# A change to a kernel

A Trainium2 kernel in raw Bass. Each change is traced through the code before it is run; then its result is given, and at the end why.

## The inputs

From the reference program:

~~~python
D_MODEL = 1024
BATCH = 1
SEQ = 512
DEPTH = 2
DEC_BATCH = 1
DEC_SEQ = 256
PAST_LEN = 128
HEAD_DIM = 64
N_ATT_HEADS = 8
N_KV_HEADS = 2
ATT_WIDTH = N_ATT_HEADS * HEAD_DIM
KV_WIDTH = N_KV_HEADS * HEAD_DIM
WINDOW = 128
BLOCK = 128
ROT_DIM = HEAD_DIM // 4
ROPE_THETA = 500000.0
MLSTM_WIDTH = D_MODEL - ATT_WIDTH
N_MLSTM_HEADS = 4
MLSTM_HEAD_DIM = MLSTM_WIDTH // N_MLSTM_HEADS
CHUNK = 128
CONV_WIDTH = 3
MIX_WIDTH = ATT_WIDTH + MLSTM_WIDTH
OFF_AQ = 0
OFF_AK = OFF_AQ + ATT_WIDTH
OFF_AV = OFF_AK + KV_WIDTH
OFF_MQ = OFF_AV + KV_WIDTH
OFF_MK = OFF_MQ + MLSTM_WIDTH
OFF_MV = OFF_MK + MLSTM_WIDTH
OFF_MO = OFF_MV + MLSTM_WIDTH
OFF_G = OFF_MO + MLSTM_WIDTH
N_GATE_COLS = 4 * N_MLSTM_HEADS
IN_WIDTH = OFF_G + N_GATE_COLS
N_MEM = 256
N_X_HEADS = 4
X_HEAD_DIM = D_MODEL // N_X_HEADS
N_EXPERTS = 16
N_GROUPS = 4
EXPERTS_PER_GROUP = N_EXPERTS // N_GROUPS
TOP_K = 2
D_FF_EXPERT = 512
MOE_BLOCK = 128
ALPHA = (2.0 * DEPTH) ** 0.25
BETA = (8.0 * DEPTH) ** -0.25
~~~

The reference program's inputs, by name, type and shape:

~~~text
x_prompt: float32 [1, 512, 1024]
x_sample: float32 [1, 256, 1024]
mem_prompt: float32 [1, 256, 1024]
mem_sample: float32 [1, 256, 1024]
w_in: float32 [2, 1024, 2832]
gate_bias: float32 [2, 16]
conv_w: float32 [2, 3, 1024]
conv_b: float32 [2, 1024]
attn_sink: float32 [2, 8]
attn_norm_g: float32 [2, 512]
mlstm_norm_g: float32 [2, 512]
w_out: float32 [2, 1024, 1024]
ln1_g: float32 [2, 1024]
ln1_b: float32 [2, 1024]
wq_mem: float32 [2, 1024, 1024]
wkv_mem: float32 [2, 1024, 2048]
wo_mem: float32 [2, 1024, 1024]
ln2_g: float32 [2, 1024]
ln2_b: float32 [2, 1024]
router_w: float32 [1024, 16]
router_bias: float32 [16]
w_gate: float32 [2, 16, 1024, 512]
w_up: float32 [2, 16, 1024, 512]
w_down: float32 [2, 16, 512, 1024]
ln3_g: float32 [2, 1024]
ln3_b: float32 [2, 1024]
~~~

## The kernel

This version passes the check below. Parts that the changes do not touch are left out, as marked.

~~~python
from contextlib import ExitStack
from collections import namedtuple
import numpy as np
import concourse.bass as bass
from concourse import mybir
F32 = mybir.dt.float32
F32R = mybir.dt.float32r
I32 = mybir.dt.int32
U32 = mybir.dt.uint32
ALU = mybir.AluOpType
ACT = mybir.ActivationFunctionType
AX = mybir.AxisListType
P = 128
DEPTH = 2
D = 1024
# ... lines 16 to 18 left out
NC = T // P
CHUNKS = tuple(n // P for n in SEQS)
BASE = (0, CHUNKS[0])
SEQ_OF = tuple(s for s in range(2) for _ in range(CHUNKS[s]))
# ... lines 23 to 26 left out
ATT = NH * HD
# ... lines 28 to 40 left out
NE = 16
# ... lines 42 to 44 left out
BLOCKS = (2 * T - NE) // P + NE
# ... lines 46 to 53 left out
C_ID, C_STRICT, C_ONES, C_MASK = 0, 128, 256, 384
# ... lines 55 to 160 left out
NSPREAD = 3
# ... lines 162 to 280 left out
def build_program(nc, x_prompt, x_sample, memory, w_kvg, w_in, gate_bias, conv_w, conv_b, attn_sink,
# ... lines 282 to 288 left out
    with ExitStack() as ctx:
        def sb(name, cols, dt=F32):
            return ctx.enter_context(nc.sbuf_tensor(name, [P, cols], dt))
        def sem(name):
            s = ctx.enter_context(nc.semaphore(name))
            return s
# ... lines 295 to 301 left out
        x_t, x_parts = sb_both("x", NC * D)
# ... lines 303 to 306 left out
        y_t, y_parts = sb_both("mixed", NC * D)
# ... lines 308 to 312 left out
        gmix = sb("mixer_norm_gains", D)
# ... lines 314 to 322 left out
        st = sb("small", 120)
        block_tokens = sb("block_tokens", ID_COLS)
        ident = cst[:, C_ID:C_ID + P]
# ... lines 326 to 380 left out
        lng = z[:, 0:D]
        lnb = z[:, D:2 * D]
# ... lines 383 to 407 left out
        gw = y_t[:, NC * D - ATT:NC * D - ATT + 2 * NC]
        y_ids = y_t[:, NC * D - ATT + 2 * NC:NC * D - ATT + 4 * NC].bitcast(I32)
        tokens = rrow[:, 0:NC * ID_COLS].rearrange("p (c n) -> p c n", c=NC)
        early = [mix[:, 12800:13824], z[:, 2048:3072], y_t[:, 3584:4608], y_t[:, 4608:5632], xb]
# ... lines 412 to 417 stand in the diff
        pick = [y_t[:, 2560 + c * P:2560 + c * P + P] for c in range(NC)]
        first_x = y_t[:, 3584:4608]
        slot_numbers = y_t[:, 3328:3456]
        def late(c):
            return mix[:, (c - NSPREAD) * D:(c - NSPREAD) * D + D]
        gathered = [sem(f"outputs_gathered{i}") for i in range(len(early))]
        gathered_late = {c: sem(f"late_outputs_gathered{c}") for c in range(NSPREAD, NC)}
        def gathers_into(layer, i):
            n = len(early)
            return 16 * (layer * len(range(i % n, len(early_rows), n)) + i // n + 1)
# ... lines 428 to 440 left out
        combined = sem("lower_outputs_combined")
        zeros_stored = sem("zeros_stored")
        out_stored = sem("out_stored")
# ... lines 444 to 472 left out
        mask_ready = sem("expert_mask_ready")
        tokens_loaded = sem("token_numbers_loaded")
        slots_ready = sem("slots_ready")
        ids_ready = sem("block_experts_ready")
# ... lines 477 to 482 stand in the diff
        x_left_ready = sem("last_chunk_left_half_ready")
        scattered = sem("slots_scattered")
        x_saved = sem("x_rows_saved")
        mem_hi = sem("memory_high_part_ready")
# ... lines 487 to 489 left out
        ln_gained = sem("layer_output_times_gain")
        ln_scaled = sem("layer_output_scaled")
        x_out = sem("layer_output_ready")
        experts = [ExpertSems(*(sem(f"{name}_{layer}") for name in ExpertSems._fields)) for layer in range(DEPTH)]
# ... lines 494 to 499 left out
        def bank_of(key):
            return banks[TILES[now[0]][key][0]]
# ... lines 502 to 523 left out
        with nc.Block() as block:
            @block.sync
            def _(sp):
# ... lines 527 to 541 left out
                for l in range(DEPTH):
                    now[0] = l
                    moe = experts[l]
                    for name, _ in UNITS[SLOTS:]:
# ... lines 546 to 561 left out
                        if name in ZERO_FILLS and l == 0:
# ... lines 563 to 568 left out
                            b0 = n * ZERO_FILLS.index(name)
# ... lines 570 to 596 left out
                    if l < DEPTH - 1:
                        sp.dma_start(kvg_raw, by_k(w_kvg[l + 1])).then_inc(kvg_loaded, 16)
                    sp.wait_ge(ids_ready, 1 * l + 1)
                    n_blocks = sp.value_load(r_nbi[0:1, 0:1], min_val=NE, max_val=BLOCKS)
                    with sp.Fori(1, n_blocks) as b:
# ... lines 602 to 614 left out
                    if l < DEPTH - 1:
                        now[0] = l + 1
                        sp.wait_ge(moe.g_filled, n_blocks + 1)
                        load_half(sp, l + 1, "q0")
                        sp.wait_ge(moe.u_filled, n_blocks + 1)
                        load_half(sp, l + 1, "q1")
                        for c in range(NC):
                            sp.wait_ge(x_out, 6 * l + c + 1)
                            sp.dma_start(x_home[c * P:(c + 1) * P, :], x[:, c, :]).then_inc(x_kept, 16)
                            if c == 2:
                                sp.wait_ge(moe.y_filled, 2 * n_blocks + 1)
                                load_half(sp, l + 1, "mk0")
                        now[0] = l
                    if l == DEPTH - 1:
                        for c in range(NC):
                            out = (y_prompt, y_sample)[SEQ_OF[c]]
                            sp.wait_ge(x_out, 6 * l + c + 1)
                            sp.dma_start(out[0].rearrange("(c p) d -> c p d", p=P)[c - BASE[SEQ_OF[c]]], x[:, c, :]).then_inc(out_stored, 16)
            @block.gpsimd
            def _(pool):
                for l in range(DEPTH):
                    now[0] = l
                    moe = experts[l]
                    tile_filled(pool, ("kvg", NC - 1))
                    nc.gpsimd.memset(va[:, :, :, MD:MD + 1], 1.0).then_inc(ones_made, 1)
# ... lines 640 to 668 left out
                    n_blocks = pool.value_load(r_nbi[0:1, 0:1], min_val=NE, max_val=BLOCKS)
                    load_tokens(slice(1, 2))
                    pool.wait_ge(x_saved, 96 * l + 16 * NC)
                    def next_block(b, at):
                        pool.wait_ge(moe.ids_loaded, 16 * b + 16)
                        pool.sem_inc(moe.gather_turn, 1)
                        gather_block()
                        pool.wait_ge(moe.x_loaded, 16 * b + 16)
                        pool.sem_inc(moe.gather_turn, 1)
                        load_tokens(at)
                    for c in range(NC):
                        if c:
                            pool.wait_ge(moe.xT_filled, 2 * c + 2)
                        next_block(c, slice(c + 2, c + 3))
# ... lines 683 to 685 left out
                    with pool.Fori(NC, n_blocks - 1) as b:
# ... lines 687 to 693 left out
                    pool.wait_ge(moe.y_stored, 32 * n_blocks)
                    pool.sem_inc(moe.all_stored, 1)
                    pool.wait_ge(moe.all_stored, 1)
                    for i, (c, a) in enumerate(early_rows):
                        if i >= len(early):
                            pool.wait_ge(combined, 9 * l + i - len(early) + 1)
                        ids = (y_ids, r_stored_ids)[a]
                        gather_outputs(early[i % len(early)], ids[:, c:c + 1], gathered[i % len(early)])
                    pool.wait_ge(moe.y_stored, 32 * n_blocks + 32)
                    pool.sem_inc(moe.all_stored, 1)
                    pool.wait_ge(moe.all_stored, 2)
                    for c in range(NSPREAD, NC):
                        gather_outputs(late(c), y_ids[:, NC + c:NC + c + 1], gathered_late[c])
                    if l == DEPTH - 1:
                        pool.wait_ge(ln_rows_loaded[2], 32 * l + 32)
                        for c in range(NC - 1):
                            pool.wait_ge(ln_scaled, c + 1)
                            nc.gpsimd.tensor_tensor(x[:, c, :], x[:, c, :], lnb, ALU.add).then_inc(x_out, 1)
            @block.scalar
            def _(act):
                for l in range(DEPTH):
# ... lines 715 to 725 left out
                    def rstd(out, var, n, scale, eps):
                        step(nc.scalar.activation(out, var, ACT.Ln, bias=eps, scale=scale))
                        return nc.scalar.activation(out, out, ACT.Exp, scale=-0.5)
                    def drain_copy(key, out, cols, parts=P):
                        tile_filled(act, key)
                        nc.scalar.activation(out, bank_of(key)[0:parts, 0:cols], ACT.Copy).then_inc(drain_sem(key), 1)
                        tile_drained(act, key)
                    act.preload_act_table_set("natural_log_exp_and_others")
                    def load_rows(layer):
                        for dst, src in ((gbias[:, :], gate_bias), (sink[:, :], attn_sink), (gmix[:, 0:ATT], attn_norm_g),
                                         (gmix[:, ATT:D], mlstm_norm_g)):
                            act.dma_start(dst, src[layer].partition_broadcast(P)).then_inc(rows_loaded, 16)
                    def drain_q(c):
                        tile_filled(act, ("q", c))
                        nc.scalar.activation(y[:, c, 0:ATT].rearrange("p (j t d) -> p t j d", j=GRP, t=NKV),
                                             bank_of(("q", c))[:, :].rearrange("p (t j d) -> p t j d", j=GRP, t=NKV),
                                             ACT.Copy).then_inc(drain_sem(("q", c)), 1)
                        tile_drained(act, ("q", c))
                    def high(key, out, n=4):
                        tile_filled(act, key)
                        nc.scalar.activation(out, bank_of(key)[:, :].rearrange("p (k t) -> p k t", k=n), ACT.Copy).then_inc(turned, 1)
# ... lines 747 to 749 left out
                    def split(name):
                        if name == "kvg":
                            act.wait_ge(kvg_loaded, 16 * now[0] + 16)
                            nc.scalar.activation(kvg_hi, kvg_raw, ACT.Copy).then_inc(w_hi, 1)
                        elif name == "wx3":
                            act.wait_ge(w3_loaded, 32 * now[0] + 32)
                            step(nc.scalar.activation(w3_hi[:, 0:5, :], w3_raw[0], ACT.Copy))
                            nc.scalar.activation(w3_hi[:, 5:8, :], w3_raw[1], ACT.Copy).then_inc(w_hi, 1)
                        else:
                            act.wait_ge(unit_loaded[slot_of(name)], loads_of(name))
                            nc.scalar.activation(half_hi(name), half_raw(name), ACT.Copy).then_inc(w_hi, 1)
# ... lines 761 to 763 left out
                    else:
                        act.wait_ge(x_out, 6 * l)
# ... lines 766 to 785 left out
                    nc.scalar.activation(rows[:, 1, 512:T], bank_of(("gs",))[0:8, 256:512], ACT.Copy).then_inc(drain_sem(("gs",)), 1)
# ... lines 787 to 793 left out
                    for c in range(NC):
                        key = ("qt", c)
                        tile_filled(act, key)
                        nc.scalar.activation(qT[:, :, c * P:(c + 1) * P],
                                             bank_of(key)[:, :].rearrange("p (j t) -> p j t", j=GRP), ACT.Copy).then_inc(drain_sem(key), 1)
                        tile_drained(act, key)
                    act.wait_ge(z_ready, 2 * l + 1)
                    nc.scalar.activation(rows[:, 5, :], rows[:, 5, :], ACT.Exp, scale=-1.0).then_inc(z_ready, 1)
                    act.wait_ge(z_ready, 2 * l + 2)
                    def stream_tile(key):
                        if key[0] == "cv":
# ... lines 805 to 812 left out
                            nc.scalar.activation(esc[:, 0:n], esc[:, 0:n], ACT.Exp, scale=-1.0).then_inc(cv_exp, 1)
                            own(cv_exp)
                        elif key[0] == "v":
                            _, c, h = key
                            tile_filled(act, key)
                            nc.scalar.activation(va[:, c, 2 * h:2 * h + 2, 0:MD],
                                                 bank_of(key)[:, 0:HALF_UNIT].rearrange("p (h d) -> p h d", h=2),
                                                 ACT.Copy).then_inc(drain_sem(key), 1)
                            tile_drained(act, key)
                        else:
                            _, c, h = key
                            o_ = y[:, c, ATT + HALF_UNIT * h:ATT + HALF_UNIT * (h + 1)]
                            act.wait_ge(o_ready, 12 * l + STREAM.index(key) - 27)
                            step(nc.scalar.activation(o_, o_, ACT.Exp, scale=-1.0))
                            step(nc.scalar.activation(o_, o_, ACT.Ln, bias=one))
                            nc.scalar.activation(o_, o_, ACT.Exp, scale=-1.0).then_inc(o_sig, 1)
# ... lines 829 to 836 left out
                    for i in range(13):
                        w = slot_tiles(i)
                        if i:
                            n = keys_of(GROUP_ORDER[i - 1][0])[1] * P
                            for j in range(GRP):
                                key = ("pt", i - 1, j)
                                tile_filled(act, key)
                                nc.scalar.activation(ptb[:, j, 0:n], bank_of(key)[:, 0:n], ACT.Copy).then_inc(drain_sem(key), 1)
# ... lines 845 to 860 left out
                    def drain_turned(key, c, h):
                        tile_filled(act, key)
                        nc.scalar.activation(xT[:, 4 * h:4 * h + 4, c * P:(c + 1) * P],
                                             bank_of(key)[:, :].rearrange("p (k t) -> p k t", k=4), ACT.Copy).then_inc(drain_sem(key), 1)
                        tile_drained(act, key)
                    pairs = []
                    for g in range(10):
                        if g < 8:
                            h, s = ML_GROUPS[g]
                            n = CHUNKS[s]
                            for d in range(2):
                                key = ("rb", g, d)
                                tile_filled(act, key)
                                nc.scalar.activation(rbc[:, d, 0:n * P], bank_of(key)[:, 0:n * P], ACT.Copy).then_inc(drain_sem(key), 1)
# ... lines 875 to 877 left out
                            for sc in range(n):
                                for d in range(2):
# ... lines 880 to 885 left out
                                    nc.scalar.activation(dec[:, len(pairs) % 2, d, 0:(hi - lo) * P], rbc[:, d, lo * P:hi * P], ACT.Exp,
                                                         scale=-1.0, bias=zn[:, col:col + 1]).then_inc(d_exp, 1)
# ... lines 888 to 903 left out
                    def load_ln(i, g_, b_):
                        act.dma_start(lng, g_[l].partition_broadcast(P)).then_inc(ln_rows_loaded[i], 16)
                        act.dma_start(lnb, b_[l].partition_broadcast(P)).then_inc(ln_rows_loaded[i], 16)
# ... lines 907 to 918 left out
                    for h in range(2):
                        nc.scalar.activation(memT_hi[:, 4 * h:4 * h + 4, :], mem_raw[:, 4 * h:4 * h + 4, :], ACT.Copy).then_inc(mem_hi, 1)
# ... lines 921 to 928 left out
                    for q in range(8):
# ... lines 930 to 933 left out
                        for key in QUARTERS[q]:
                            if key[0] == "km":
                                drain_copy(key, km[:, key[1], :], 512)
                            else:
                                tile_filled(act, key)
                                nc.scalar.activation(vm[:, 2 * key[2]:2 * key[2] + 2, 256 * key[1]:256 * key[1] + 256],
                                                     bank_of(key)[:, :].rearrange("p (m n) -> p m n", m=2), ACT.Copy).then_inc(drain_sem(key), 1)
# ... lines 941 to 949 left out
                    def drain_qx(j, s):
                        key = ("qx", j, s)
                        tile_filled(act, key)
                        if s == 0:
                            nc.scalar.activation(qx_seq[0][:, j, :, :], bank_of(key)[:, :].rearrange("p (g t) -> p g t", g=2),
                                                 ACT.Copy).then_inc(drain_sem(key), 1)
                        else:
                            nc.scalar.activation(qx_seq[1][:, j, :], bank_of(key)[:, 0:256], ACT.Copy).then_inc(drain_sem(key), 1)
# ... lines 958 to 970 left out
                    for i in range(12):
# ... lines 972 to 985 left out
                        if i:
# ... lines 987 to 993 left out
                            nc.scalar.activation(xpt[:, 2 * hp:2 * hp + 2, :, (c % 2) * P:(c % 2 + 1) * P],
                                                 bank_of(key)[:, :].rearrange("p (h m t) -> p h m t", h=2, m=MC),
                                                 ACT.Copy).then_inc(drain_sem(key), 1)
# ... lines 997 to 1009 left out
                    nc.scalar.activation(xpt[:, 2 * hp:2 * hp + 2, :, P:2 * P],
                                         bank_of(key)[:, :].rearrange("p (h m t) -> p h m t", h=2, m=MC),
                                         ACT.Copy).then_inc(drain_sem(key), 1)
# ... lines 1013 to 1015 left out
                    def split_part(i, signal, blocks):
                        raw, _, hi = expert_part(i)
                        act.wait_ge(signal, 16 * blocks)
                        nc.scalar.activation(hi, raw, ACT.Copy).then_inc(moe.high_ready, 1)
                    for key in ROUTER_ORDER:
# ... lines 1021 to 1024 left out
                        elif key[0] == "rl":
                            c0, n = ROUTER_PARTS[key[1]]
                            tile_filled(act, key)
                            nc.scalar.activation(r_s[:, c0 * NE:(c0 + n) * NE], bank_of(key)[:, 0:n * NE], ACT.Exp,
                                                 scale=-1.0).then_inc(drain_sem(key), 1)
# ... lines 1030 to 1039 left out
                    if l < DEPTH - 1:
# ... lines 1041 to 1046 left out
                    def block_xT():
                        for h in range(2):
                            nc.scalar.activation(xbT_hi[:, 4 * h:4 * h + 4, :], banks[h][:, :].rearrange("p (k t) -> p k t", k=4),
                                                 ACT.Copy).then_inc(moe.xT_high_ready, 1)
# ... lines 1051 to 1054 left out
                    n_blocks = act.value_load(r_nbi[0:1, 0:1], min_val=NE, max_val=BLOCKS)
                    act.sem_inc(moe.g_ready, 1)
                    act.sem_inc(moe.yl_ready, 1)
                    act.sem_inc(moe.y_stored, 32)
                    by_block = slots_y.rearrange("(b p) d -> b p d", p=P)
                    def expert_block(b, last):
                        y_at = last_yb if last else yb
# ... lines 1062 to 1065 left out
                        nc.scalar.activation(hbT[:, 0:2, :], banks[4][:, 0:256].rearrange("p (k t) -> p k t", k=2), ACT.Copy).then_inc(moe.hTl_ready, 1)
# ... lines 1067 to 1070 left out
                        nc.scalar.activation(hbT[:, 2:4, :], banks[3][:, 256:512].rearrange("p (k t) -> p k t", k=2), ACT.Copy).then_inc(moe.hT_ready, 1)
                        if last:
                            act.wait_ge(spread_turned, l + 1)
                            nc.scalar.activation(spread_t[:, :], banks[0][:, 0:NSPREAD * P], ACT.Copy).then_inc(spread_ready, 1)
                        if not last:
                            split_part(0, moe.ga_loaded, b + 2)
                        elif l < DEPTH - 1:
# ... lines 1078 to 1082 left out
                        nc.scalar.activation(y_at[:, 0:512], banks[5][:, :], ACT.Copy).then_inc(moe.yl_ready, 1)
                        act.wait_ge(moe.yl_ready, b + 2)
# ... lines 1085 to 1089 left out
                        else:
                            act.wait_ge(moe.y_filled, 2 * b + 3)
                            nc.scalar.activation(y_at[:, 512:D], banks[6][:, :], ACT.Copy).then_inc(moe.yr_ready, 1)
                        act.wait_ge(moe.yr_ready, b + 2)
                        act.dma_start(by_block[b, :, 512:D], y_at[:, 512:D]).then_inc(moe.y_stored, 16)
                        if last and l < DEPTH - 1:
# ... lines 1096 to 1098 left out
                    with act.Fori(0, n_blocks - 1) as b:
                        expert_block(b, False)
                    expert_block(n_blocks - 1, True)
                    act.preload_act_table_set("natural_log_exp_and_others")
                    for c in range(NC + 2):
                        if l < DEPTH - 1 and 1 <= c <= NC:
                            now[0] = l + 1
                            for h in range(2):
                                high_x(("xn", c - 1, h), c - 1, h)
                            now[0] = l
# ... lines 1109 to 1117 stand in the diff
                                drain_q(c - 2)
                            if c == NC - 1:
                                split("mk0")
                            now[0] = l
            @block.vector
            def _(dve):
                for l in range(DEPTH):
# ... lines 1125 to 1221 left out
                    def scans(src_a, src_b, op0, op1, out):
                        for lo, n in ((0, 512), (512, 256)):
                            w = slice(lo, lo + n)
                            v.tensor_tensor_scan(r[2][:, w], src_a[:, w], src_b[:, w], 0.0, op0, op1)
                            back = slice(lo + n - 1, lo - 1 if lo else None, -1)
# ... lines 1227 to 1234 left out
                    def tile_finish(i):
                        key = STREAM[i]
                        if key[0] == "cv":
                            _, j, s = key
                            n, lo = SEQS[s], BASE[s] * P
# ... lines 1240 to 1249 left out
                    def stream_tile(key):
# ... lines 1251 to 1266 left out
                        if key[0] == "o":
# ... lines 1268 to 1272 left out
                            dve.sem_inc(o_ready, 1)
# ... lines 1274 to 1575 left out
                    dve.sem_inc(moe.low_ready, 3)
                    dve.sem_inc(moe.h_done, 1)
                    dve.sem_inc(moe.yr_ready, 1)
# ... lines 1579 to 1589 left out
                    step(v.bn_stats(stats[:, 6:12], x[:, 5, 512:D]))
                    v.bn_aggr(st[:, 42:44], stats).then_inc(ln_var, 1)
                    own(ln_var)
                    for h in range(2):
                        xh, w = x[:, 5, 512 * h:512 * h + 512], slice(512 * h, 512 * h + 512)
# ... lines 1595 to 1597 left out
                        v.scalar_tensor_tensor(out=xh, in0=xh, scalar=st[:, 43:44], in1=lnb[:, w], op0=ALU.mult,
# ... lines 1599 to 1646 left out
                    for a, s_ in ((0, sa), (1, sb_)):
                        step(v.tensor_tensor(by_chunk(r_t1, NC), by_chunk(r_slot, NC), s_.unsqueeze(2).broadcast_to([P, NC, NE]), ALU.is_equal))
                        step(v.tensor_tensor(r_t1, r_t1, r_w, ALU.mult))
                        step(v.tensor_reduce(gw[:, a * NC:(a + 1) * NC], by_chunk(r_t1, NC), AX.X, ALU.add))
# ... lines 1651 to 1653 left out
                    step(v.scalar_tensor_tensor(out=r_gw_stored, in0=r_last_slot, scalar=0.0, in1=gw[:, NC:2 * NC],
# ... lines 1655 to 1658 left out
                    for c in range(NSPREAD):
                        v.tensor_scalar(spread_rows[c], slot_numbers, r_last_slot[:, c:c + 1], gw[:, NC + c:NC + c + 1],
                                        ALU.is_equal, ALU.mult).then_inc(spread_made, 1)
                    for c in range(NSPREAD, NC):
                        v.tensor_scalar(late_scale[c], ident, gw[:, NC + c:NC + c + 1], None, ALU.mult).then_inc(spread_made, 1)
                    n_blocks = dve.value_load(r_nbi[0:1, 0:1], min_val=NE, max_val=BLOCKS)
                    if l < DEPTH - 1:
# ... lines 1666 to 1668 left out
                    def add_stored(i):
                        c, a = early_rows[i]
                        w = (gw, r_gw_stored)[a][:, c:c + 1]
                        dve.wait_ge(gathered[i % len(early)], gathers_into(l, i))
                        v.scalar_tensor_tensor(out=x[:, c, :], in0=early[i % len(early)], scalar=w, in1=x[:, c, :],
                                               op0=ALU.mult, op1=ALU.add).then_inc(combined, 1)
                        dve.wait_ge(combined, 9 * l + i + 1)
                    def expert_block(b, last):
# ... lines 1677 to 1682 left out
                            low_block_xT(b + 1)
                            low_part(0, 4 * b + 5)
                            low_part(1, 4 * b + 6)
                        else:
# ... lines 1687 to 1692 stand in the diff
                            now[0] = l
                        if not last:
                            dve.wait_ge(moe.y_stored, 32 * b + 32)
                            dve.wait_ge(moe.y_filled, 2 * b + 3)
                            v.tensor_copy(yb[:, 512:D], banks[6][:, :]).then_inc(moe.yr_ready, 1)
                            low_part(2, 4 * b + 7)
                            low_part(3, 4 * b + 8)
                    with dve.Fori(0, n_blocks - 1) as b:
                        expert_block(b, False)
                    expert_block(n_blocks - 1, True)
                    dve.wait_ge(ln_rows_loaded[2], 32 * l + 32)
                    def combine(c):
                        xc = x[:, c, :]
                        if l == DEPTH - 1:
                            if c >= 2:
                                dve.wait_ge(ln_scaled, c - 1)
                            o = 40 + 2 * (c % 2)
                            stats = st[:, 70:82]
                            for h in range(2):
                                tile_filled(dve, ("sq", c, h))
                                step(v.bn_stats(stats[:, 6 * h:6 * h + 6], bank_of(("sq", c, h))[:, :]))
# ... lines 1714 to 1716 left out
                        if c < NSPREAD:
# ... lines 1718 to 1720 left out
                                tile_filled(dve, ("sp", c, h))
                                v.tensor_tensor(xh, xh, bank_of(("sp", c, h))[:, :], ALU.add).then_inc(drain_sem(("sp", c, h)), 1)
                            for h in range(2):
                                tile_drained(dve, ("sp", c, h))
                            now[0] = l
                        else:
                            dve.wait_ge(gathered_late[c], l * 16 + 16)
                            step(v.scalar_tensor_tensor(out=xc, in0=late(c), scalar=gw[:, NC + c:NC + c + 1],
# ... lines 1729 to 1734 left out
                    def gain_summed(c):
                        o = 40 + 2 * (c % 2)
                        for h in range(2):
                            v.scalar_tensor_tensor(out=x[:, c, 512 * h:512 * h + 512], in0=bank_of(("sq", c, h))[:, :],
# ... lines 1739 to 1744 stand in the diff
                        xc, o = x[:, c, :], 40 + 2 * (c % 2)
                        dve.wait_ge(ln_rstd, 18 * l + 12 + c + 1)
                        v.scalar_tensor_tensor(out=xc, in0=xc, scalar=st[:, o + 1:o + 2], in1=lnb,
                                               op0=ALU.mult, op1=ALU.add).then_inc(x_out, 1)
# ... lines 1749 to 1753 left out
                    if l < DEPTH - 1:
                        for c in range(NC):
# ... lines 1756 to 1764 left out
                            if c + 1 >= NSPREAD and c + 1 < NC:
                                add_stored(c + 4)
# ... lines 1767 to 1772 left out
                        now[0] = l + 1
                        low_weights("mk0")
                        now[0] = l
                    else:
# ... lines 1777 to 1787 stand in the diff
                    now[0] = l
                    moe = experts[l]
                    def take(key):
                        b, use = TILES[now[0]][key]
                        if use:
                            pe.wait_ge(drained[b], use)
                        return banks[b]
                    def done(ins, key):
                        ins.then_inc(filled[TILES[now[0]][key][0]], 1)
                    def unit_ready(name):
                        pe.wait_ge(w_lo, len(SPLITS) * l + SPLITS[name] + 1)
                    def spread_last(name, c):
                        pe.wait_ge(spread_ready, l)
                        for h in range(2):
# ... lines 1802 to 1818 stand in the diff
                                ins = pe.matmul(ps, lhs[i](k), rhs[j](k), start=k == 0 and a == 0, stop=k == ks - 1 and a == 2)
                        return ins
                    def by_token(c, lo):
                        return lambda k: x_hi[:, k, c * P:(c + 1) * P], lo
                    def columns(name, at=0, n=HALF_UNIT):
                        hi, lo = half_hi(name), half_lo(name)
                        return lambda k: hi[:, k, at:at + n], lambda k: lo[:, k, at:at + n]
                    def turn4(key, source):
                        ps = take(key)
                        for k in range(4):
                            ins = pe.transpose(ps[:, k * P:(k + 1) * P], source(k), ident)
                        done(ins, key)
                    def product(key, n, lhs, rhs, ks=KD):
                        ps = take(key)
                        for k in range(ks):
                            ins = pe.matmul(ps[:, 0:n], lhs(k), rhs(k), start=(k == 0), stop=(k == ks - 1))
                        done(ins, key)
                    def turn_x(c):
                        if l:
                            pe.wait_ge(x_out, 6 * l - 6 + c + 1)
# ... lines 1839 to 1842 left out
                    def first_products(c, part):
                        tokens_of = by_token(c, lambda k: x_lo[:, c, k, :])
                        if part == "kvg":
# ... lines 1846 to 1849 left out
                            ps = take(key)
                            done(three(ps[:, 0:KVG], tokens_of, (lambda k: kvg_hi[:, k, :], lambda k: kvg_lo[:, k, :])), key)
                        else:
                            key = ("q", c)
                            ps = take(key)
# ... lines 1855 to 1857 left out
                            done(three(ps[:, HALF_UNIT:512], tokens_of, columns("q1")), key)
# ... lines 1859 to 1872 left out
                    for name, g in (("gi", 0), ("gf", 1)):
                        ps = take((name,))
                        for c in range(4):
                            ins = pe.transpose(ps[0:8, c * P:(c + 1) * P], gate_cols(c, g), ident)
                        done(ins, (name,))
                    ps = take(("gs",))
                    for g in range(2):
                        for c in (4, 5):
                            o = g * 256 + (c - 4) * P
                            ins = pe.transpose(ps[0:8, o:o + P], gate_cols(c, g), ident)
                    done(ins, ("gs",))
                    pe.wait_ge(k_roped, 1 * l + 1)
                    for name, cs in (("kt0", range(0, 4)), ("kt1", range(4, 6))):
                        ps = take((name,))
                        for c in cs:
                            o = (c - cs[0]) * P
                            ins = pe.transpose(ps[:, o:o + P], kv[:, c, 0:P], ident)
                        done(ins, (name,))
# ... lines 1891 to 1894 left out
                    ps = take(("cw",))
                    done(pe.transpose(ps[:, 0:32], z[0:32, 0:P], ident[0:32, 0:32]), ("cw",))
                    def turn_gates():
                        pe.wait_ge(z_ready, 2 * l + 2)
                        ps = take(("zt",))
                        for a, row in ((0, 4), (1, 5)):
                            for c in range(NC):
                                o = a * 48 + c * 8
                                ins = pe.transpose(ps[:, o:o + 8], rows[:, row, c * P:(c + 1) * P], ident[0:8, 0:8])
                        done(ins, ("zt",))
                    def stream_tile(key):
                        ps = take(key)
                        if key[0] == "cv":
# ... lines 1908 to 1910 left out
                            lo, n, c0 = BASE[s] * P, SEQS[s], BASE[s]
# ... lines 1912 to 1914 left out
                            done(three(out, columns(name, j % 2 * P, P), tokens_of), key)
                        else:
# ... lines 1917 to 1919 left out
                            done(three(ps[:, 0:HALF_UNIT], by_token(c, lambda k: x_lo[:, c, k, :]), columns(name)), key)
                    tile_drained(pe, ("qt", NC - 1))
                    tile_drained(pe, ("kt1",))
                    for i in range(13):
                        w = slot_tiles(i)
                        def turn_probs(j):
# ... lines 1926 to 1928 left out
                            ps = take(key)
                            for k in range(nb):
                                ins = pe.transpose(ps[:, k * P:(k + 1) * P], probs[:, j, k * P:(k + 1) * P], ident)
                            done(ins, key)
                        if i < 12:
                            c, n = GROUP_ORDER[i]
                            k0, nb, _ = keys_of(c)
                            hp = slice(n * HD, (n + 1) * HD)
                            for j in range(GRP):
                                key = ("sc", i, j)
                                ps = take(key)
# ... lines 1940 to 1989 left out
                            tile_drained(pe, ("st", gg, n - 1))
# ... lines 1991 to 1999 left out
                    for key in OUT_ORDER:
                        if key[0] == "yt":
                            c = key[1]
                            pe.wait_ge(y_ml, 8 * l + (7 if SEQ_OF[c] == 0 else 8))
# ... lines 2004 to 2126 left out
                    for key in ROUTER_ORDER:
# ... lines 2128 to 2139 left out
                        elif key[0] == "b0":
                            if key[1][0] == 0:
                                first_ps = take(("b0", 0)), take(("b0", 1))
                            for c in key[1]:
                                pe.wait_ge(picks_ready, 6 * l + c + 1)
                                for h in range(2):
                                    ins = pe.matmul(first_ps[h][:, :], pick[c], x[:, c, 512 * h:512 * h + 512],
                                                    start=c == 0, stop=c == NC - 1)
                                    if c == NC - 1:
                                        done(ins, ("b0", h))
                        elif key[0] == "rp":
                            take(("rl", 0))
                            for c in key[1]:
                                logits(0, c)
                        elif key[0] == "rl":
                            c0, n = ROUTER_PARTS[key[1]]
                            if key[1]:
                                take(key)
                            for c in range(c0 if key[1] else 2, c0 + n):
                                ins = logits(key[1], c)
                            done(ins, key)
                        else:
# ... lines 2162 to 2164 left out
                            ps = take(key)
# ... lines 2166 to 2179 left out
                            done(ins, key)
# ... lines 2181 to 2183 left out
                    def turn_block(source):
                        for h in range(2):
                            if source is first_x:
                                tile_drained(pe, ("b0", h))
                            for k in range(4):
                                q = 4 * h + k
                                ins = pe.transpose(banks[h][:, k * P:(k + 1) * P], source[:, q * P:(q + 1) * P], ident)
# ... lines 2191 to 2193 left out
                    n_blocks = pe.value_load(r_nbi[0:1, 0:1], min_val=NE, max_val=BLOCKS)
                    pe.sem_inc(moe.g_filled, 1)
                    pe.sem_inc(moe.u_filled, 1)
                    pe.sem_inc(moe.y_filled, 1)
                    parts = [expert_part(i) for i in range(6)]
                    def expert_block(b, last):
                        pe.wait_ge(moe.xT_ready, b + 1)
                        if last:
                            pe.wait_ge(spread_made, 6 * l + 6)
                            for c in range(NSPREAD):
                                ins = pe.transpose(banks[0][:, c * P:c * P + P], spread_rows[c], ident)
                            ins.then_inc(spread_turned, 1)
# ... lines 2206 to 2224 left out
                        for k in range(2):
                            ins = pe.transpose(banks[4][:, k * P:(k + 1) * P], hb[:, k * P:(k + 1) * P], ident)
# ... lines 2227 to 2231 left out
                        for k in range(2, 4):
                            ins = pe.transpose(banks[3][:, k * P:(k + 1) * P], hb[:, k * P:(k + 1) * P], ident)
                        ins.then_inc(moe.hT_filled, 1)
                        pe.wait_ge(moe.yl_ready, b + 1)
                        pe.wait_ge(moe.yr_ready, b + 1)
# ... lines 2237 to 2245 left out
                    with pe.Fori(0, n_blocks - 1) as b:
                        expert_block(b, False)
                    expert_block(n_blocks - 1, True)
                    if l < DEPTH - 1:
                        pe.wait_ge(moe.yl_ready, n_blocks + 1)
                        pe.wait_ge(moe.yr_ready, n_blocks + 1)
                    else:
                        for c in range(NC):
                            sum_up(c)
        with nc.Block() as end:
            @end.sync
            def _(sp):
                sp.wait_ge(out_stored, 16 * NC)
_INS = ["x_prompt", "x_sample", "memory", "w_kvg", "w_in", "gate_bias", "conv_w", "conv_b", "attn_sink",
        "attn_norm_g", "mlstm_norm_g", "w_out", "ln1_g", "ln1_b", "wq_mem", "wkv_mem", "wo_mem", "ln2_g", "ln2_b",
        "router_w", "router_bias", "w_gate", "w_up", "w_down", "ln3_g", "ln3_b"]
def by_partition(w, n):
    lead, rows, cols = w.shape[:-2], w.shape[-2], w.shape[-1]
    w = w.reshape(-1, rows // P, P, cols // n, n).transpose(0, 3, 2, 1, 4)
    return np.ascontiguousarray(w.reshape(lead + (() if cols == n else (cols // n,)) + (P, rows // P * n)))
# ... lines 2266 to 2279 left out
def kernel(**inputs):
# ... lines 2281 to 2291 left out
    outs = [nc.dram_tensor(f"out_{i}", [1, n, D], F32, kind="ExternalOutput").ap() for i, n in enumerate(SEQS)]
# ... lines 2293 to 2295 left out
~~~

## The check

Each version is built for the chip and then run in the instruction-level simulator with its race detector on. The run must end, and the outputs must be finite and agree with the reference within bounds. A version can fail by a data race, a semaphore race, a deadlock, NaN or inf, wrong values, a read of memory that it has not written, or a refusal by the build. The simulator fills memory that was never written with NaN and refuses most reads of bytes that still belong to an earlier tile. The race detector takes semaphore waits and drains, with what follows from them, as order. Queue order serves between TensorE's matmuls and transposes, except in the row-tile case below; on another engine it does not order a compute instruction's write after an earlier compute instruction's read, whatever the distance. It also counts as data races, when nothing orders them, two engines on one PSUM bank and 32-partition quadrant, reads included; two matmuls from different row tiles of one tiling mode into one bank and quadrant; and two Pool instructions in which different Q7 cores both read or both write the same 16 partitions, the cores being counted from each operand's start partition. A wait on an engine's compute instruction covers its earlier compute instructions. Most reads of SBUF or PSUM bytes last written under another tensor's name are refused, padding included.

## Change 1, to the kernel above

~~~diff
--- before.py
+++ after.py
@@ -412,6 +412,7 @@
         early_rows = [(0, 0), (0, 1), (1, 0), (1, 1), (2, 0), (2, 1), (3, 0), (4, 0), (5, 0)]
         spread_rows = [y_t[:, 2560 + c * P:2560 + c * P + P] for c in range(NSPREAD)]
         late_scale = {c: y_t[:, 2560 + c * P:2560 + c * P + P] for c in range(NSPREAD, NC)}
+        early_scale = {c: spread_rows[c - NSPREAD] for c in range(NSPREAD, NC)}
         last_yb = mix[:, M_CONV:M_CONV + D]
         spread_t = mix[:, M_CONV + D:M_CONV + D + NSPREAD * P]
         spread = [spread_t[:, c * P:c * P + P] for c in range(NSPREAD)]
@@ -477,6 +478,7 @@
         x_scaled = sem("x_scaled")
         spread_made = sem("spread_rows_made")
         spread_turned = sem("spread_rows_turned")
+        early_scaled = sem("early_scales_made")
         spread_ready = sem("spread_ready")
         numbers_loaded = sem("slot_numbers_loaded")
         picks_ready = sem("first_block_picks_ready")
@@ -1109,9 +1111,11 @@
                         if c < NC:
                             ln_scale(12 + c)
                             if l == DEPTH - 1:
-                                act.wait_ge(ln_gained, c + 1)
                                 o = 40 + 2 * (c % 2)
-                                nc.scalar.activation(x[:, c, :], x[:, c, :], ACT.Copy, scale=st[:, o + 1:o + 2]).then_inc(ln_scaled, 1)
+                                for h in range(2 if c == NC - 1 else 1):
+                                    w = slice(512 * h, 512 * h + 512) if c == NC - 1 else slice(0, D)
+                                    act.wait_ge(ln_gained, c + h + 1)
+                                    nc.scalar.activation(x[:, c, w], x[:, c, w], ACT.Copy, scale=st[:, o + 1:o + 2]).then_inc(ln_scaled, 1)
                         if l < DEPTH - 1:
                             now[0] = l + 1
                             if c >= 2:
@@ -1687,6 +1691,10 @@
                             now[0] = l + 1
                             if l < DEPTH - 1:
                                 low_weights("q0")
+                            if l == DEPTH - 1:
+                                dve.wait_ge(spread_turned, l + 1)
+                                for c in range(NSPREAD, NC):
+                                    v.tensor_scalar(early_scale[c], ident, gw[:, c:c + 1], None, ALU.mult).then_inc(early_scaled, 1)
                             dve.wait_ge(x_scaled, 6 * l + 6)
                             for i in range(6):
                                 add_stored(i)
@@ -1739,6 +1747,8 @@
                                                    scalar=st[:, o:o + 1], in1=lng[:, 512 * h:512 * h + 512],
                                                    op0=ALU.subtract, op1=ALU.mult).then_inc(drain_sem(("sq", c, h)), 1)
                         tile_drained(dve, ("sq", c, 0))
+                        if c == NC - 1:
+                            dve.sem_inc(ln_gained, 1)
                         tile_drained(dve, ("sq", c, 1))
                         dve.sem_inc(ln_gained, 1)
                     def shift(c):
@@ -1777,11 +1787,11 @@
                         for c in range(NC):
                             combine(c)
                             gain_summed(c)
-                            if c < NSPREAD:
-                                add_stored(6 + c)
-                        dve.wait_ge(ln_scaled, NC)
                         dve.wait_ge(x_out, 6 * l + NC - 1)
-                        v.tensor_tensor(x[:, NC - 1, :], x[:, NC - 1, :], lnb, ALU.add).then_inc(x_out, 1)
+                        for h in range(2):
+                            w = slice(512 * h, 512 * h + 512)
+                            dve.wait_ge(ln_scaled, NC + h)
+                            v.tensor_tensor(x[:, NC - 1, w], x[:, NC - 1, w], lnb[:, w], ALU.add).then_inc(x_out, 1)
             @block.tensor
             def _(pe):
                 for l in range(DEPTH):
@@ -1802,17 +1812,25 @@
                             ps = take((name, c, h))
                             done(pe.matmul(ps[:, :], spread[c], last_yb[:, 512 * h:512 * h + 512], start=True, stop=True), (name, c, h))
                     def sum_up(c):
-                        pe.wait_ge(combined, 9 * l + (2 * c + 2 if c < NSPREAD else c + 4))
+                        pe.wait_ge(combined, 9 * l + min(2 * c + 2, 6))
                         pe.wait_ge(spread_ready, l + 1)
-                        pick_, rows_ = (spread[c], last_yb) if c < NSPREAD else (late_scale[c], late(c))
+                        if c >= NSPREAD:
+                            i = early_rows.index((c, 0))
+                            pe.wait_ge(early_scaled, c - NSPREAD + 1)
+                            pe.wait_ge(gathered[i % len(early)], gathers_into(l, i))
                         for h in range(2):
-                            pe.matmul(take(("sq", c, h))[:, :], ident, x[:, c, 512 * h:512 * h + 512], start=True, stop=False)
+                            w = slice(512 * h, 512 * h + 512)
+                            ps = take(("sq", c, h))
+                            pe.matmul(ps[:, :], ident, x[:, c, w], start=True, stop=False)
                             if c >= NSPREAD:
+                                pe.matmul(ps[:, :], early_scale[c], early[i % len(early)][:, w], start=False, stop=False)
                                 pe.wait_ge(gathered_late[c], 16 * l + 16)
-                            if c == 0:
-                                pe.wait_ge((moe.yl_ready, moe.yr_ready)[h], n_blocks + 1)
-                            done(pe.matmul(bank_of(("sq", c, h))[:, :], pick_, rows_[:, 512 * h:512 * h + 512],
-                                           start=False, stop=True), ("sq", c, h))
+                                ins = pe.matmul(ps[:, :], late_scale[c], late(c)[:, w], start=False, stop=True)
+                            else:
+                                if c == 0:
+                                    pe.wait_ge((moe.yl_ready, moe.yr_ready)[h], n_blocks + 1)
+                                ins = pe.matmul(ps[:, :], spread[c], last_yb[:, w], start=False, stop=True)
+                            done(ins, ("sq", c, h))
                     def three(ps, lhs, rhs, ks=KD):
                         for k in range(ks):
                             for a, (i, j) in enumerate(((0, 0), (0, 1), (1, 0))):
~~~

### Trace

1. The diff, hunk by hunk.
   - Hunk 1: `early_scale`, for c = 3..5, aliases `spread_rows[0..2]`, that is y_t columns 2560..2943.
   - Hunk 2: new semaphore `early_scaled`.
   - Hunk 3 (ACT, last layer): the scale of x for c = 5 is split into two 512-column halves, each with its own `ln_gained` wait and `ln_scaled` increment.
   - Hunk 4 (DVE, last block of the last layer): wait on `spread_turned`, then three `tensor_scalar` writes of `early_scale`.
   - Hunk 5 (DVE): `gain_summed(5)` adds a second `ln_gained` increment.
   - Hunk 6 (DVE, last layer): `add_stored(6..8)` and the single lnb add for c = 5 are removed; two half adds come in, each incrementing `x_out`.
   - Hunk 7 (PE, `sum_up`): new `combined` threshold, waits on `early_scaled` and `gathered`, and a third matmul for c >= 3.

2. Hunks 1, 2 and 4. Could `early_scale` be overwritten too early or read unwritten? PE reads `spread_rows` in the transposes ending with `ins.then_inc(spread_turned, 1)`. DVE then has `dve.wait_ge(spread_turned, l + 1)`, which for l = 1 is 2, before its three writes. Those writes cover 2560..2943. `late_scale` is 2944..3327, `slot_numbers` 3328..3455, and early[2] starts at 3584, so there is no overlap. The earlier DVE writes of the same bytes are ordered by PE's `pe.wait_ge(spread_made, 6 * l + 6)`, which precedes the transposes. The input `gw[:, c:c+1]` lies at y_t 5632 + c; early[3] ends at 5632, so `gw` is intact. An [P, 1] scalar with the SBUF input `ident` is the form already used for `late_scale`, and an SBUF write from DVE is legal.

3. Does the new DVE wait deadlock? PE reaches the spread transposes at the top of its last block, after `moe.xT_ready` and `spread_made` 6l+6. The `spread_made` increments are issued by DVE before its block loop, and `low_block_xT(b + 1)` is called in DVE's preceding block. Neither stands after the new wait in the printed lines. The wait closes.

4. Hunk 7, `combined`. In layer 1 it now goes from 9 to 15, since only add_stored(0..5) remain. Thresholds: c = 0 gives 11, c = 1 gives 13, c = 2..5 give 15. Rows (0,0), (0,1) make 2; chunk 1 makes 4; chunk 2 makes 6. Pool's gathers i = 5..8 wait for 9 + 1 .. 9 + 4, at most 13. None of the printed waits needs 16 to 18 in layer 1. Layer 0 still calls `add_stored(c + 4)` for i = 6, 7, 8, reaching 9.

5. Is x[:, 3..5, :] complete when PE reads it at `combined` 15? DVE passes `dve.wait_ge(x_scaled, 6 * l + 6)` before add_stored(0), so 15 follows the scaling of all six chunks. Closed through that wait.

6. The early rows on PE. `early_rows.index((c, 0))` gives 6, 7, 8 for c = 3, 4, 5, slots 1, 2, 3. Each of these slots gets two gathers a layer, so `gathers_into(1, 6)` = 16 * (1*2 + 1 + 1) = 64, the total of four gathers. Gather 6 is issued only after `combined` 11, after DVE has consumed row 1 from that slot, itself after its gather at 48. No other increment can make 64. Slot 1 is z 2048..3071, and lnb is z 1024..2047, so the LN rows do not clash. Slots 2 and 3 are y_t 3584..5631, clear of `early_scale` and `gw`. No later gather refills them in this layer.

7. The matmuls. `early_scale[c]` is diag(gw[:, c]), so its transpose times the gathered rows gives row p times its weight, the same term `add_stored` would have added with `gw` for a = 0. The flags are start True/False, False/False, False/True in a 512-column fp32 bank. The Trainium skill's PSUM page has the first matmul clear the bits and later ones accumulate, and the three are issued one after another into one bank. `late_scale` is covered by `spread_made`, and `late(c)` by `gathered_late`. The `early_scaled` thresholds are 1, 2, 3 against three DVE increments. This closes.

8. Hunks 3 and 5. `ln_gained` takes 1..5 for c = 0..4, then 6 after `tile_drained(dve, ("sq", c, 0))` and 7 after half 1. ACT for c = 5 waits 6 for columns 0..511 and 7 for 512..1023; these match the halves. `ln_scaled` becomes 1..5, then 6 and 7. DVE's `combine(5)` waits `ln_scaled` 4, before any half counts; Pool waits for c + 1 up to 5. The counts hold.

9. Hunk 6, ends of the chain. In layer 1 `x_out` starts at 6, as ACT's `act.wait_ge(x_out, 6 * l)` and PE's `6 * l - 6 + c + 1` require. Pool adds lnb for c = 0..4, giving 7..11. DVE waits 6 + 5 = 11.
   - h = 0: waits `ln_scaled` 6, adds on x[:, 5, 0:512], increments `x_out` to 12.
   - h = 1: waits `ln_scaled` 7, adds on x[:, 5, 512:1024], increments `x_out` to 13.

10. Who takes those values? On the sync queue, unchanged: `sp.wait_ge(x_out, 6 * l + c + 1)` followed by a store of `x[:, c, :]`, all 1024 columns. For c = 5 the wait is 6 + 5 + 1 = 12. Does 12 imply both halves? It is reached by the h = 0 add alone; the h = 1 add supplies 13, which no printed wait asks for.

11. Does anything else order the store after the h = 1 add? The preceding store waits are 7..11 and the sync loop has no `ln_scaled` wait. A completion of the h = 0 add covers DVE's earlier instructions, not the following one. Nor does the h = 1 add wait on the store: its only wait is `ln_scaled` 7, from ACT. So the DMA's read of x[:, 5, 512:1024] and the DVE write of the same bytes are unordered. ACT's right-half scaling is likewise not covered by `x_out` 12, so it too is an unordered write against the store. The final `out_stored` wait comes after the store and orders nothing here.

12. Weighing. The scale, gather and accumulation changes close; the riskiest of them, rewriting `spread_rows`, closes on `spread_turned`. The output side does not: the store of chunk 5 is released by the first half's increment while its second half is still to be written, whatever the schedule. The detector should report it as a data race on SBUF. Stale values in the right half of the last chunk would be the consequence, but they are only seen by comparing outputs after the run. The forecast is a data race between the last store and the h = 1 writes.

Verdict before the run: it fails with a data race (chance of passing: 3 in 100).

### Result

The version failed with a data race.

~~~text
RaceCondition: Single-core race (core 0)
READ(x) without proper synchronization with prior op WRITE(x) which is DVE instruction #2102, but this READ is only synchronized with DVE instructions through #2101. The current op is SDMA packets on HWDGE queue of SP (qSPDynamicHW) engines 0,1,2,3,4,5,6,7,8,9,10,11,12,13,14,15 (#324 on engine 0).
Prior Instruction I-9136 : DVE TensorTensor wait:S[layer_output_scaled]>=7 out=[dt.float32@x_set+5632:[[6144, 128], [1, 512]]] in=[dt.float32@x_set+5632:[[6144, 128], [1, 512]], dt.float32@scratch_set+1536:[[3080, 128], [1, 512]]] op=AluOpType.add  update:S[layer_output_ready]++1
Current Instruction I-395 :  SP DMACopy wait:S[layer_output_ready]>=12 out=[dt.float32@out_1_set+131072:[[1024, 128], [1, 1024]]] in=[dt.float32@x_set+5120:[[6144, 128], [1, 1024]]] queue=qSPDynamicHW mode=Copy oob_is_err=True cce_op=AluOpType.bypass single_packet=False ant_dge_precooked=True  update:S[out_stored]+=16
~~~

## Trying a fix

Steps 10 and 11 found this fault: DVE #2102, I-9136, is the h = 1 add, behind layer_output_scaled >= 7, while the store I-395 waits only for layer_output_ready >= 12 and is synchronized through #2101. The last chunk's store has to wait for 13.

~~~diff
--- before.py
+++ after.py
@@ -631,5 +631,5 @@
                         for c in range(NC):
                             out = (y_prompt, y_sample)[SEQ_OF[c]]
-                            sp.wait_ge(x_out, 6 * l + c + 1)
+                            sp.wait_ge(x_out, 6 * l + c + 1 + (1 if c == NC - 1 else 0))
                             sp.dma_start(out[0].rearrange("(c p) d -> c p d", p=P)[c - BASE[SEQ_OF[c]]], x[:, c, :]).then_inc(out_stored, 16)
             @block.gpsimd
~~~

In layer 1 x_out reaches 6, Pool raises it to 11, and the two DVE halves to 12 and 13. A wait for 13 covers both adds and, through layer_output_scaled >= 7, the right-half scaling on ACT. The total is exactly 13, so the wait can end, and out_stored still gets 16 * NC. The remaining risk is a fault in the new PE terms or the early_scale writes that the race hid; their printed counts close. Chance of passing: 90 in 100.

The patched version passed the check.

The run confirms the count: with 13 asked for, the race is gone and every wait ends; the patched version was not run on a chip. The patch cures the fault, since all 1024 columns are read by one store, which now waits for the adds of both halves. It gives up storing the left half while the right is still being added; two half stores, waiting for 12 and 13, with the `out_stored` wait raised by 16, would keep that. No run tested the other hunks alone.

## Why change 1 failed

The deciding rule comes from the code: a wait for at least a count covers only the writes needed to reach that count and what is ordered before them, so any other write of bytes that the store reads needs an order of its own. Before the change one add wrote the whole chunk, and its single increment made the count for which the store waits. The Trainium skill's overview calls unsynchronised access to the same memory a real hazard, so a chip could store a half that is not yet shifted (not run).

The trace in hindsight. Steps 10 and 11 decided it, and both hold.

Step 11 also names ACT's right-half scaling as unordered with the store. That follows from the code, though the message names only the DVE add. In the patched version the wait for 13 covers it, since the right add waits for `ln_scaled` 7.

Step 3 rests partly on left-out lines, as those that raise `moe.xT_ready` are not printed. The patched version keeps the hunks of steps 2 to 8, and its pass shows no fault in them together in the simulator: the reuse of `spread_rows`, the third matmul, and the counts of `combined`, `gathered` and `ln_gained`.

To carry over. When a producer's single signalled write is split into two, each with its own increment, recount every wait on that semaphore, a DMA store on another queue included: a threshold that meant the whole row now means only its first half.
